# A change to a kernel

A Trainium2 kernel in raw Bass. Each change is traced through the code before it is run; then its result is given, and at the end why.

## The inputs

From the reference program:

~~~python
D_MODEL = 1024
BATCH = 1
SEQ = 256
DEPTH = 2
N_MIXERS = 2
CONV_WIDTH = 3
ATTN_GROUPS = ((128, 1), (512, 4), (2048, 16))
N_GROUPS = len(ATTN_GROUPS)
HEADS_PER_GROUP = 5
HEAD_DIM = 64
ATTN_WIDTH = N_GROUPS * HEADS_PER_GROUP * HEAD_DIM
ROPE_THETA = 10000.0
D_FF = 2816
N_EXPERTS = 8
TOP_K = 2
D_FF_EXPERT = 2816
RMS_EPS = 1e-6
N_EVEN = (DEPTH + 1) // 2
N_ODD = DEPTH // 2
CTX_LEN = 256
GRID_W = 64
N_EVEN_2 = (DEPTH + 1) // 2
N_ODD_2 = DEPTH // 2
EPS = 1e-6
ML_HEADS = 4
ML_DQK = 128
ML_DV = 128
ML_CHUNK = 64
ML_QK_W = ML_HEADS * ML_DQK
ML_W = ML_HEADS * ML_DV
ML_GATES = 4 * ML_HEADS
GLA_HEADS = 4
GLA_DK = 64
GLA_DV = 128
GLA_LR = 16
GLA_TAU = 16.0
GLA_CHUNK = 32
GLA_QK_W = GLA_HEADS * GLA_DK
GLA_W = GLA_HEADS * GLA_DV
MIX_W = ML_W + GLA_W
IN_SIZES = (ML_QK_W, ML_QK_W, ML_W, ML_W, ML_GATES, GLA_QK_W, GLA_QK_W, GLA_W, GLA_W, 2 * GLA_LR)
IN_WIDTH = sum(IN_SIZES)
RW_HEAD = 64
RW_HEADS = D_MODEL // RW_HEAD
RW_DECAY_LR = 64
RW_A_LR = 64
def setup_inputs(seed=0):
    out = dict(first_inputs(seed))
    for name, value in second_inputs(seed + 1).items():
        if name != "x":
            out[name + "_2"] = value
    return out
def setup_inputs(seed=0):
    import zlib
    import numpy as np
    out = dict(_drawn_inputs(seed))
    spreads = {}
    factors = {'ffn_conv_b_2': 6.811,
     'ev_conv_b_2': 33.261,
     'ev_gla_b_2': 4.989,
     'ev_head_g_2': 64.0,
     'rw_w1_2': 8.0,
     'rw_w2_2': 8.0,
     'rw_a0_2': 4.938,
     'rw_a1_2': 5.036,
     'rw_a2_2': 4.935}
    for name, (base, spread) in spreads.items():
        noise = np.random.default_rng([zlib.crc32(name.encode()), seed]).standard_normal(out[name].shape)
        drawn = base * np.exp(spread * noise) if base else spread * noise
        out[name] = jnp.asarray(drawn.astype(out[name].dtype))
    for name, factor in factors.items():
        out[name] = (out[name] * factor).astype(out[name].dtype)
    return out
~~~

## The kernel

This version passes the check below. Parts that the changes do not touch are left out, as marked.

~~~python
import numpy as np
import concourse.bass as bass
from concourse import mybir
F32 = mybir.dt.float32
I32 = mybir.dt.int32
U32 = mybir.dt.uint32
ALU = mybir.AluOpType
ACT = mybir.ActivationFunctionType
AX = mybir.AxisListType
P = 128
D = 1024
KD = D // P
S = 256
T = 2 * S
F = 2816
KF = F // P
# ... lines 17 to 23 left out
LAT = slice(S, T)
CTX = slice(0, S)
GRID_W = 64
# ... lines 27 to 34 left out
    at, out = 0, {}
# ... lines 36 to 46 left out
WIDE = 512
class Signal:
    def __init__(self, nc, name):
        self.sem = nc.alloc_semaphore(name)
        self.base = 0
    def at(self, n):
        return self.base + n
class Share:
    def __init__(self, sem, base):
        self.sem, self.base = sem, base
    def at(self, n):
        return self.base + n
class Link:
    def __init__(self, signal, eng):
        self.s, self.eng, self.n, self.turn, self.per = signal, eng, 0, None, 0
# ... lines 62 to 79 left out
    def close(self):
        self.s.base += self.n
# ... lines 82 to 87 left out
        self.H = sb("H", [P, KD, T])
        self.W = sb("W", [P, 16384])
        self.vec = sb("vec", [P, NVEC])
        self.const = sb("const", [P, NCONST])
# ... lines 92 to 95 left out
        self.ps = nc.alloc_psum_tensor("ps", [P, 8, 512], F32)
# ... lines 97 to 102 left out
        self.hat = sb("hat", [P, 4, P])
        self.reset = sb("reset", [P, 8 * (CH + 1)])
        self.stored = [nc.alloc_semaphore(f"stored_{i}") for i in range(4)]
        self.w_in = [nc.alloc_semaphore(f"weights_in_{i}") for i in range(RING)]
        self.unit = 0
        sig = lambda n: Signal(nc, n)
        self.mm = sig("matmul_done")
# ... lines 110 to 115 left out
        self.dvel = sig("dve_order")
# ... lines 117 to 134 left out
    def v(self, name, i=0, n=1):
        s = VEC[name].start + i
        return self.vec[:, s:s + n]
    def slot(self, u):
        return (self.unit + u) % RING
    def landed(self, u):
        return 16 * ((self.unit + u) // RING + 1)
def weave(units, more, early=0):
    order, v = [(1, i) for i in range(early)], early
# ... lines 144 to 150 left out
    def __init__(self, owner, more=0, seven=0, early=0):
        self.product = {}
        self.units = -(-len(owner) // UT)
        self.order = weave(self.units, more, early)
        self.place = {x: i for i, x in enumerate(self.order)}
        self.unit_done, self.out_done, self.signals, n = [], {}, set(), 0
# ... lines 157 to 172 left out
        self.total = n
    def at(self, u):
        return self.place[0, u]
    def beside(self, u):
        i, last = self.place[0, u] + 1, len(self.order)
        while i < last and self.order[i][0] == 1:
            yield i, self.order[i][1]
            i += 1
# ... lines 181 to 183 left out
def refill(k, sp, unit_done, n_units, turn=None, per=0, total_units=None, ahead=None, first=0):
# ... lines 185 to 194 left out
def gemm(k, pe, n_out, kt, rhs, out, before, signals, first=0, turn=None, rounds=0, plan=None, ada=None, ready=None,
         abreast=1, shared_bank=False, more=None):
    at_first = [o * kt + kk for kk in range(kt) for o in range(abreast)]
    for i in [first + t for t in at_first] + list(range(first + abreast * kt, first + n_out * kt)):
        o, kk = divmod(i - first, kt)
        u, p = divmod(i, UT)
        at = u if plan is None else plan.at(u)
# ... lines 202 to 210 left out
        mm = pe.matmul(out(o), lhsT=k.ring[:, k.slot(at), p * P:(p + 1) * P], rhs=rhs(kk),
                       start=kk == 0 and not (shared_bank and o % 2), stop=kk == kt - 1, skip_group_check=shared_bank)
# ... lines 213 to 218 left out
    def __init__(self, k, groups, c, width, bank, done=None):
        self.k, self.groups, self.c, self.width, self.bank = k, groups, c, width, bank
        self.done = done or k.mm
        self.units = groups * KD // 4
        self.at = 7 if width == 1 else 22
        part = self.at + 32
        first = 0 if width == 1 else 312
# ... lines 226 to 240 left out
class Several:
    def __init__(self, *each):
        self.each = each
        self.units = sum(m.units for m in each)
        self.done = each[0].done if each else None
    def unit(self, pe, place, v):
        for m in self.each:
            if v < m.units:
                return m.unit(pe, place, v)
            v -= m.units
class Filling:
    def __init__(self, k, ada, place):
        self.k, self.ada, self.place, self.given = k, ada, place, 0
        self.done, self.base = ada.done, ada.done.base
        self.done.base += ada.units
# ... lines 256 to 259 left out
    def refill(self, sp, first=0, n=None):
# ... lines 261 to 265 left out
    def wait(self, eng, n=None):
# ... lines 267 to 274 left out
            def unit(u):
                sp.dma_start(k.ring[:, u, :], k.a["weights"][u]).then_inc(k.w_in[u], 16)
            sp.dma_start(k.vec[:, :], k.a["vectors"]).then_inc(vec_in.sem, 16)
            unit(0)
            sp.dma_start(k.X[:, :, LAT], k.a["tokens"][:, :, LAT]).then_inc(k.dma.sem, 16)
# ... lines 280 to 288 left out
        def _(pe):
            pe.wait_ge(k.dvel.sem, 3)
            for v in range(ada.units):
                ada.unit(pe, v, v)
# ... lines 293 to 308 left out
        def _(pool):
            rms.add(pool)
# ... lines 311 to 315 left out
    def __init__(self, k, ada, rows, tail):
        self.k, self.ada, self.rows, self.tail = k, ada, rows, tail
        self.copied, self.turned, self.taken = (k.shared("modulation_" + n, 1) for n in ("copied", "turned", "taken"))
        self.n = ada.width * ada.groups
    def scalar(self, act):
        act.activation(self.rows, self.k.ps[:, self.ada.bank, :], ACT.Copy).then_inc(self.copied.sem, 1)
# ... lines 322 to 332 left out
        link = Link(k.dvel, dve)
# ... lines 334 to 340 left out
        def _(act):
            finish.scalar(act)
        @block.tensor
        def _(pe):
            finish.tensor(pe)
        @block.vector
        def _(dve):
            finish.vector(dve)
def finish1(k, ada, i, rows, late=None):
    def tail(dve, link, columns):
        def add(m, first, n, at):
            link(dve.tensor_tensor(m.rearrange("p (o s h) -> p o s h", s=4, h=1), columns[:, first:first + n],
                                   k.v("mod_b", at, 4 * n).rearrange("p (o s h) -> p o s h", s=4, h=1), ALU.add))
# ... lines 354 to 372 left out
def ada1(k, bank, groups=6, done=None):
    return Modulation(k, groups, 0, 1, bank, done)
def ada2(k, bank, done=None):
# ... lines 376 to 378 left out
    def __init__(self, k, name, blocks, at, squares=KD):
# ... lines 380 to 385 left out
        self.first = True
# ... lines 387 to 409 left out
    def __init__(self, k):
        self.k = k
        self.tiles = [k.W[:, 12288 + S * i:12288 + S * (i + 1)] for i in range(KD)]
        self.squares, self.added, self.sums = (k.shared(f"context_{n}", c) for n, c in (("squares", KD), ("added", KD - 1), ("sums", 1)))
        self.kept = k.sm[:, 420:422]
    def scalar(self, act):
        for i in range(KD):
            act.activation(self.tiles[i], self.k.X[:, i, CTX], ACT.Square).then_inc(self.squares.sem, 1)
# ... lines 418 to 429 left out
    def vector(self, dve):
        dve.wait_ge(self.sums.sem, self.sums.at(1))
        dve.tensor_copy(self.kept, self.k.ps[:, 3, 0:2])
class Beside(Rms):
    def __init__(self, k, cols, sq, total):
        super().__init__(k, "beside", range(cols.start // P, cols.stop // P), 400)
        self.added = k.shared("beside_added", KD - 2)
        n = cols.stop - cols.start
        self.sq, self.total = [x[:, 0:n] for x in sq], total[:, 0:n]
    def square(self, act, o, src):
        if o >= 2:
            act.wait_ge(self.added.sem, self.added.at(max(1, o - 2)))
        act.activation(self.sq[o % 2], src, ACT.Square).then_inc(self.squares.sem, 1)
# ... lines 443 to 459 left out
        self.cols, self.n = cols, n
# ... lines 461 to 465 left out
        at = 2 if o == 0 else o % 2
# ... lines 467 to 502 left out
    def __init__(self, k, cols, scale, shift, rms):
        self.k, self.cols, self.scale, self.shift, self.rms = k, cols, scale, shift, rms
        self.halves = [(h, c) for h, c in enumerate((CTX, LAT)) if c.start >= cols.start and c.stop <= cols.stop]
        self.normed, self.h = k.shared("normed", KD), k.shared("input_ready", KD)
    def tensor(self, pe):
        self.rms.add_tiles(pe)
        self.rms.to_all(pe)
    def vector(self, dve):
        k, cols = self.k, self.cols
        self.rms.invert(dve)
        for i in range(KD):
            dve.tensor_tensor(k.H[:, i, cols], k.X[:, i, cols], k.ps[:, Rms.SPREAD, cols], ALU.mult).then_inc(self.normed.sem, 1)
# ... lines 515 to 522 left out
    def ready(self, eng, i):
        eng.wait_ge(self.h.sem, self.h.at(i + 1))
# ... lines 525 to 528 left out
        self.rms.SPREAD = 7
        self.before, self.Y, self.n = before, Y, cols.stop - cols.start
        self.part, self.changed, self.odd = k.shared("part", KD), k.shared("changed", KD - 3), k.shared("odd_changed", 3)
        self.sums_of_x, self.tail = k.sm[:, 408:412], k.sm[:, 412:416]
    def tensor(self, pe):
        self.before.add_last(pe)
        self.before.to_all(pe)
        self.rms.to_all(pe)
    def vector(self, dve, then=lambda i: None, later=0):
        k, cols, Y, before, rms = self.k, self.cols, self.Y, self.before, self.rms
        own = rms.own
        link = Link(k.dvel, dve)
# ... lines 541 to 548 left out
        both = k.ps[:, Ahead.SUMS, 0:2 * NB].rearrange("p (s b) -> p s b", s=2)
# ... lines 550 to 584 left out
    def pool(self, pool):
        k, cols = self.k, self.cols
        for i in self.BY_POOL:
            pool.wait_ge(self.part.sem, self.part.at(self.PARTS.index(i) + 1))
            pool.tensor_tensor(k.X[:, i, cols], k.X[:, i, cols], self.Y[:, i, 0:self.n], ALU.add).then_inc(self.odd.sem, 1)
# ... lines 590 to 604 left out
        self.before = k.sm[:, 400:404]
        self.six, self.context, self.part = k.sm[:, 402:408], k.sm[:, 420:422], k.sm[:, 416:418]
        self.sums_of_x = k.sm[:, 408:412]
    def tensor(self, pe):
        k, rms = self.k, self.rms
# ... lines 610 to 619 left out
        k, rms, part = self.k, self.rms, self.part
        columns = k.ps[:, Rms.COLUMNS, :]
        link = Link(k.dvel, dve)
        dve.tensor_scalar(rms.r[:, 0:2], self.context, 1.0 / D, EPS, ALU.mult, ALU.add)
        total = self.pairs[0]
# ... lines 625 to 652 left out
        k, rms = self.k, self.rms
# ... lines 654 to 670 left out
    def __init__(self, k, layer, which, cols):
        self.k, self.layer, self.which, self.cols = k, layer, which, cols
        self.g = k.sm[:, 0:16].rearrange("p (t h) -> p t h", h=2)
        self.known = k.shared("gate_known", 1)
        self.halves = [(h, c) for h, c in enumerate((CTX, LAT)) if c.start >= cols.start and c.stop <= cols.stop]
    def vector(self, dve):
        v = 3 * self.which + 2
        dve.tensor_tensor(self.g, self.k.mod2[:, self.layer, v * 8:v * 8 + 8, :],
                          self.k.v("norm_g2", self.layer * 32 + (2 * self.which + 1) * 8, 8).unsqueeze(2).to_broadcast([P, 8, 2]),
                          ALU.mult).then_inc(self.known.sem, 1)
# ... lines 681 to 696 left out
        def _(pe):
            rms.add_tiles(pe)
            rms.to_all(pe)
        @block.scalar
        def _(act):
            rms.take_root(act)
# ... lines 703 to 714 left out
    n_out, h, units = 24, S // 2, 12
# ... lines 716 to 718 left out
    unit_done, out_done, signals, total = p.unit_done, p.out_done, p.signals, p.total
    done = {("C21", 0): 8, ("C12", 0): 8, ("first", 0): 2}
    for n, name in enumerate(("S1", "S3", "S2", "S4")):
        done[name, 1] = n + 1
    for n, name in enumerate(("T1", "T3", "T2", "T4")):
        done[name, 0] = n + 5
# ... lines 725 to 731 left out
    seven = Seven(k, p, k.H[:, :, LAT], S, (n_out + 8) * S, done)
    seven.top = lambda u: Z[:, CONV_ORDER[2 * u], h:S]
    seven.bottom = lambda u: Z[:, CONV_ORDER[2 * u + 1], :]
# ... lines 735 to 738 left out
            sp.dma_start(k.X[:, :, CTX], k.a["tokens"][:, :, CTX]).then_inc(k.dma.sem, 16)
# ... lines 740 to 748 left out
                pe.wait_ge(k.act.sem, k.act.at(done["first", u - 1]))
            def sums_done(u):
                pe.wait_ge(k.dve.sem, k.dve.at(done["S4", u] if u > 1 else done["T4", 0]))
# ... lines 752 to 776 left out
                dve.wait_ge(k.act.sem, k.act.at(done["first", u]))
                dve.wait_ge(k.dve.sem, k.dve.at(done["C12", u]))
# ... lines 779 to 786 left out
            def gated(u):
                outputs(u)
                for i in (2 * u - 16, 2 * u - 15):
                    link.mark(dve.tensor_tensor(tmp[:, i, :], tmp[:, i, :], Z[:, i, :], ALU.mult))
# ... lines 791 to 807 left out
def stage_out_residual(k, x, gate, rms, finishes, context=None):
    nc = k.nc
    unit_done, out_done, signals, total = plan([i // KD for i in range(8 * KD)])
    with nc.Block() as block:
        @block.sync
        def _(sp):
            refill(k, sp, unit_done, U_SQ)
# ... lines 815 to 840 left out
        def _(pool):
            if context:
                context.pool(pool)
            rms.add(pool)
# ... lines 845 to 848 left out
    P1, P6, P7, P5, P2, P4, P3 = range(1, 8)
    FIRST, SEVENTH, FIFTH, SIXTH = 0, 1, 2, 3
    def __init__(self, k, plan, B, n, at, done):
        self.k, self.plan, self.h, self.done = k, plan, n // 2, done
        h = self.h
        self.B = lambda a, b: B[:, 4 * a - 4:4 * a, h * b - h:h * b]
# ... lines 855 to 858 left out
        self.T = [None] + [take(4 * h).rearrange("p (k t) -> p k t", k=4) for _ in range(4)]
        self.S = [take(4 * WIDE).rearrange("p (s n) -> p s n", s=4) for _ in range(2)]
# ... lines 861 to 864 left out
    def quarter(self, u):
        w = self.k.ring[:, self.k.slot(self.plan.at(u)), :]
        return lambda a, b: w[:, WIDE * (2 * a + b - 3):WIDE * (2 * a + b - 2)]
    def bank(self, b):
        return self.k.ps[:, b, 0:self.h]
    def product_done(self, eng, u, n):
        eng.wait_ge(self.k.mm.sem, self.k.mm.at(self.plan.product[u] + n))
# ... lines 872 to 896 left out
    def copy_first(self, act, u):
        self.product_done(act, u, self.P1)
        act.activation(self.x1[u % 2], self.bank(self.FIRST), ACT.Copy).then_inc(self.k.act.sem, 1)
# ... lines 900 to 967 left out
        def _(sp):
            refill(k, sp, unit_done, len(p.order))
# ... lines 970 to 982 left out
            def before_down(o):
                pe.wait_ge(k.dve.sem, k.dve.at(dves if o < 4 else dves + o - 3))
                if o == 7:
                    finish.tensor(pe)
# ... lines 987 to 1013 left out
        def _(pool):
            rms.add(pool)
# ... lines 1016 to 1069 left out
        def _(sp):
            sp.dma_start(pos, k.a["positions"]).then_inc(k.dma.sem, 16)
            refill(k, sp, unit_done, 12)
# ... lines 1073 to 1127 left out
        def _(sp):
            sp.dma_start(mask, k.a["attn_mask"]).then_inc(k.dma.sem, 16)
            fill.refill(sp, 0, 12)
            sp.wait_ge(k.dma.sem, k.dma.at(16))
# ... lines 1132 to 1140 left out
        def _(act):
            act.activation(sin, sin, ACT.Sin).then_inc(k.act.sem, 1)
            act.activation(cos, cos, ACT.Sin).then_inc(k.act.sem, 1)
# ... lines 1144 to 1166 left out
        def _(sp):
            fill.refill(sp, 12, 12)
# ... lines 1169 to 1207 left out
        def _(sp):
            fill.refill(sp, 24)
# ... lines 1210 to 1321 left out
        def _(sp):
            sp.dma_start(k.W[:, 8192:8192 + 4 * S], k.a["scan_mask"]).then_inc(k.dma.sem, 16)
# ... lines 1324 to 1349 left out
        def _(pool):
            pool.iota(moe.columns.bitcast(I32), pattern=[[1, 2 * P]], base=0,
                      channel_multiplier=0).then_inc(k.pool.sem, 1)
# ... lines 1353 to 1542 left out
def stage_experts(k, moe, gate):
# ... lines 1544 to 1556 left out
    with nc.Block() as block:
# ... lines 1558 to 1569 left out
        def _(pe):
# ... lines 1571 to 1611 left out
            for g in range(groups):
                for c in range(CHUNKS):
                    for half in range(2):
                        w = {}
                        for r in ((0, 1, 2), (2, 0, 1))[half]:
# ... lines 1617 to 1623 left out
                            for kk in range(4):
# ... lines 1625 to 1627 left out
                                for e, first, n, at in ROUNDS[r]:
                                    mm = pe.matmul(ps[at:at + n, r, :], lhsT=moe.Hg[:, kt, FIRST * e + first:FIRST * e + first + n],
                                                   rhs=w[e][:, kk * WIDE:(kk + 1) * WIDE], start=kt == 0, stop=kt == KD - 1,
                                                   skip_group_check=True)
# ... lines 1632 to 1641 left out
                for u in range(KF // 2):
                    w = [weights(g, KF + u, e) for e in range(4)]
                    wait(pe, "a", nth(g, u, 2) + 1)
                    for r in ((0, 1, 2), (2, 0, 1))[u % 2]:
                        for f in (2 * u, 2 * u + 1):
                            for half in range(2):
# ... lines 1648 to 1650 left out
                                for e, first, n, to in ROUNDS[r]:
                                    mm = pe.matmul(ps[to:to + n, 3 - 3 * half + r, :], lhsT=moe.A[:, f, r, to:to + n],
                                                   rhs=w[e][:, at:at + 512], start=f == 0, stop=f == KF - 1,
                                                   skip_group_check=True)
# ... lines 1655 to 1688 left out
        def _(dve):
# ... lines 1690 to 1697 left out
            def gated(g):
# ... lines 1699 to 1712 left out
            def take(g, o):
                wait(dve, "given", KD * g + o + 1)
                x = k.X[:, o, LAT]
                dve.scalar_tensor_tensor(x, ps[:, 3 + o % 2, 0:S], gate(o), x, ALU.mult, ALU.add).then_inc(sem["x"].sem, 1)
# ... lines 1717 to 1743 left out
class SecondSlots:
    def __init__(self, k, moe, gate, unit0):
        self.k, self.moe, self.gate, self.unit0 = k, moe, gate, unit0
        self.uses = [len(range(s, EXPERT_UNITS, 4)) for s in range(4)]
        self.side = k.W[:, 8192:16384].rearrange("p (s n) -> p s n", s=4)
    def landed(self, eng, u, t):
        eng.wait_ge(self.k.side_in[u % 4], t * (16 * self.uses[u % 4]) + 16 * (u // 4 + 1))
    def slot(self, t):
        k = self.k
        return Slot(k, self.moe, t, k.mm2, k.act2, k.dve2, lambda u: self.side[:, u % 4, :], lambda eng, u: self.landed(eng, u, t))
    def turns(self, eng, body, last=lambda: None):
        n = eng.value_load(self.moe.n_over[0:1, 0:1], min_val=0, max_val=5)
        with eng.If(n > 0):
            with eng.Fori(0, n) as t:
                body(t)
                eng.wait_ge(self.k.dve2.sem, self.slot(t).value(self.k.dve2, DVE_SLOT))
                last()
    def sync(self, sp):
        k = self.k
        def body(t):
            first = sp.value_load(self.moe.over_unit[0:1, bass.ds(t, 1)], min_val=0, max_val=GROUP_UNITS + 3)
            for u in range(EXPERT_UNITS):
                if u >= 4:
                    sp.wait_ge(k.mm2.sem, self.slot(t).value(k.mm2, MM_UNIT[u - 4]))
# ... lines 1768 to 1770 left out
    def tensor(self, pe):
        self.turns(pe, lambda t: self.slot(t).tensor(pe))
    def scalar(self, act):
        self.turns(act, lambda t: self.slot(t).scalar(act))
    def vector(self, dve):
        self.turns(dve, lambda t: self.slot(t).vector(
            dve, dve.value_load(self.moe.over[0:1, bass.ds(t, 1)], min_val=0, max_val=2 * NE - 1), self.gate))
class Square:
    def __init__(self, k, cols, Y, gate, rms):
        self.k, self.cols, self.Y, self.gate, self.rms = k, cols, Y, gate, rms
        self.n = cols.stop - cols.start
        self.unit_done, self.out_done, self.signals, self.total = plan([i // KD for i in range(8 * KD)])
    def vector(self, dve):
        k = self.k
        link = Link(k.dvel, dve)
        for o in range(KD - 1):
            dve.wait_ge(k.act.sem, k.act.at(o + 1))
            self.rms.cross(dve, link, o, self.Y)
        link.close()
    def scalar(self, act, out, done=lambda o: o):
        k = self.k
        for o in range(8):
            act.wait_ge(k.mm.sem, k.mm.at(self.out_done[done(o)]))
            self.rms.square(act, o, out(o))
            self.gate.out(act, self.Y, o, out(o)).then_inc(k.act.sem, 1)
    def end(self):
        k = self.k
# ... lines 1798 to 1815 stand in the diff
        dve.wait_ge(k.act.sem, k.act.at(f + 1))
        dve.tensor_tensor(A[:, f, :], k.ps[:, (2 * f + 1) % 4, 0:n], conv[:, f % 2, 0:n],
                          ALU.mult).then_inc(k.dve.sem, 1)
    with nc.Block() as block:
        @block.sync
        def _(sp):
            refill(k, sp, unit_done, len(p.order))
        @block.tensor
        def _(pe):
            pre.tensor(pe)
            def before(o):
                if o >= 4:
# ... lines 1828 to 1845 stand in the diff
            gate.vector(dve)
# ... lines 1847 to 1871 stand in the diff
                        ins.then_inc(k.dve.sem, 1)
# ... lines 1873 to 1884 stand in the diff
            rms.add(pool)
        @block.scalar
        def _(act):
            pre.scalar(act)
            for f in range(KF):
                act.wait_ge(k.dve.sem, k.dve.at(conv_done(f)))
                act.activation(conv[:, f % 2, 0:n], conv[:, f % 2, 0:n], ACT.Gelu_apprx_tanh).then_inc(k.act.sem, 1)
            for o in range(8):
                act.wait_ge(k.mm.sem, k.mm.at(out_done[down0 + o]))
                if o == 0:
# ... lines 1895 to 1906 stand in the diff
def up_done(f):
    return 2 * f + 3 if f < KF - 1 else 2 * KF
class Even:
    def __init__(self, k):
        W = k.W
# ... lines 1912 to 1914 left out
        self.gate = t(6144, 8)
# ... lines 1916 to 1918 left out
        self.C = [[W[:, 14864:15376], W[:, 15376:15888]], [k.hat[:, :, :].rearrange("p a b -> p (a b)"), k.reset[:, 0:T]]]
# ... lines 1920 to 1924 left out
        self.rows, self.w2, self.I, self.F, self.e, self.B = (self.gate[:, i, :] for i in range(6))
        self.L = [[free(0), free(1)], [free(2), free(3)]]
def stage_even_project(k, ev, pre, slots):
    nc = k.nc
    n_out = 21
    owner = [i // KD for i in range(n_out * KD)]
    unit_done, out_done, signals, total = plan(owner)
# ... lines 1932 to 1936 left out
    conv = range(1, 9)
# ... lines 1938 to 1941 left out
    with nc.Block() as block:
# ... lines 1943 to 1949 left out
        def _(pe):
# ... lines 1951 to 1957 left out
            def before(o):
                if o == 4:
                    pe.wait_ge(sem["rows"], 1)
                elif 5 <= o < 13:
                    pe.wait_ge(sem["conv"], o - 4)
# ... lines 1963 to 1982 left out
            for u in range(m_units):
                pe.wait_ge(k.w_in[k.slot(U_EV + u)], k.landed(U_EV + u))
# ... lines 1985 to 1998 left out
        def _(dve):
            order = [0]
# ... lines 2001 to 2143 left out
def stage_even_mix(k, ev, done, square):
# ... lines 2145 to 2172 left out
    with nc.Block() as block:
# ... lines 2174 to 2348 left out
        def _(act):
            def decay(n):
                j, l, z = steps[n]
                C, E, D = ev.C[j][z], mx.E[n % 2], mx.D[n % 2]
# ... lines 2353 to 2469 left out
        def _(pool):
# ... lines 2471 to 2481 left out
            def scale(i):
# ... lines 2483 to 2493 left out
        def _(dve):
# ... lines 2495 to 2499 left out
            def initial(j):
                dve.wait_ge(sem["gram"], j + 1)
                for h in range(2):
                    bank = (5 + h) if j == 0 else (7, 3)[h]
# ... lines 2504 to 2521 left out
            def place(n):
# ... lines 2523 to 2546 left out
            def normalise(u):
                h, z = divmod(u, 2)
                dve.wait_ge(sem["av"], u + 1)
                both = ps[:, 2:4, 0:258].rearrange("p a (t c) -> p a t c", t=2)
# ... lines 2551 to 2575 left out
            def gated(i):
                dve.wait_ge(sem["turned"], i + 1)
                o = order[i]
                dve.scalar_tensor_tensor(ev.gate[:, o, :], ps[:, i % 2, :], k.v("headg", o), ev.gate[:, o, :],
                                         ALU.mult, ALU.mult).then_inc(sem["gated"], 1)
# ... lines 2581 to 2614 left out
    square.end()
# ... lines 2616 to 2620 left out
def block2_even(k, slots):
    both = slice(0, T)
# ... lines 2623 to 2625 left out
    Y = k.W[:, 11264:15360].rearrange("p (o t) -> p o t", o=KD)
    free = halves_of(k.W[:, 15360:16384])
    tiles = lambda x: ([x(i) for i in range(3)], [x(i) for i in range(3, 6)])
    beside_square = tiles(lambda i: k.W[:, (3 + i) * T:(4 + i) * T])
    rms = Ahead(k, both, halves_of(k.W[:, 0:2 * T]), k.W[:, 2 * T:3 * T], *beside_square)
    stage_even_mix(k, ev, done, Square(k, both, Y, Gate(k, 0, 0, both), rms))
    ada = ada2(k, 6)
# ... lines 2633 to 2639 stand in the diff
def first_low(k):
    return k.W[:, LOW:LOW + 512]
def stage_rwkv_project(k, pre):
    nc = k.nc
    XX = k.W[:, 0:4096].rearrange("p (o t) -> p o t", o=KD)
    XB = [k.W[:, 4096 * (b + 1):4096 * (b + 2)].rearrange("p (o t) -> p o t", o=KD) for b in range(2)]
    out = k.W[:, 12288:14336].rearrange("p (o t) -> p o t", o=4)
    owner = [i // KD for i in range(27 * KD)]
    unit_done, out_done, signals, total = plan(owner)
    last = [7, 15, 23, 24, 25, 26]
    tokens = lambda n: LAT if n in (0, 5) else slice(0, T)
    rows = S // GRID_W
    place = lambda o: k.ps[:, o // 2, (o % 2) * S:(o % 2) * S + S]
    turned, shifted = k.shared("turned", KD), k.shared("shifted", 2 * KD)
    with nc.Block() as block:
        @block.sync
        def _(sp):
            refill(k, sp, unit_done, 14, ahead=14)
            sp.wait_ge(k.mm.sem, k.mm.at(out_done[last[1]]))
            sp.dma_start(first_low(k), k.a["rw_tiles"][0]).then_inc(k.low_in[0], 16)
        @block.tensor
        def _(pe):
            pre.tensor(pe)
            for n in range(6):
# ... lines 2664 to 2668 left out
                if n == 0:
                    gemm(k, pe, KD, KD, lambda kk: XB[0][:, kk, LAT], place, before, signals, abreast=KD, shared_bank=True,
                         ready=lambda eng, kk: eng.wait_ge(k.dve.sem, k.dve.at(kk + 1)))
# ... lines 2672 to 2675 left out
        def _(dve):
            def shift(i):
                quarter = i // 2
# ... lines 2679 to 2683 left out
                xg, hg = (y[:, LAT].rearrange("p (r c) -> p r c", r=rows) for y in (x, h))
# ... lines 2685 to 2699 left out
            for n in range(1, 6):
                if n >= 2:
                    dve.wait_ge(k.mm.sem, k.mm.at(out_done[last[n - 2]]))
# ... lines 2703 to 2705 left out
        def _(pool):
            pre.pool(pool)
        @block.scalar
        def _(act):
            def then(i):
                pre.ready(act, i)
                act.activation(XX[:, i, :], k.H[:, i, :], ACT.Copy, scale=-1.0).then_inc(turned.sem, 1)
            pre.scalar(act, then)
            for o in range(24):
                act.wait_ge(k.mm.sem, k.mm.at(out_done[o | 1 if o < KD else o]))
# ... lines 2716 to 2718 left out
                act.activation(out[:, o % 4, c], place(o) if o < KD else k.ps[:, o % 4, c], ACT.Copy).then_inc(k.act.sem, 1)
                act.wait_ge(k.act.sem, k.act.at(o + 1))
                act.dma_start(k.a["rkv"][o % 8, :, o // 8, c], out[:, o % 4, c]).then_inc(k.stored[o % 4], 16)
            for o, f in ((24, ACT.Tanh), (25, ACT.Copy)):
                act.wait_ge(k.mm.sem, k.mm.at(out_done[o]))
                act.activation(k.X[:, 2 * (o - 24):2 * (o - 24) + 2, CTX],
                               k.ps[:, o % 4, :].rearrange("p (a t) -> p a t", a=2), f).then_inc(k.act.sem, 1)
            act.wait_ge(k.mm.sem, k.mm.at(out_done[26]))
            act.activation(k.X[:, 5, CTX], k.ps[:, 2, LAT], ACT.Sigmoid).then_inc(k.act.sem, 1)
# ... lines 2728 to 2733 left out
class Scan:
    TILES = 8
    SA, U, Y = (3, 4), (5, 6), 7
    def __init__(self, k):
# ... lines 2738 to 2794 left out
def stage_rwkv(k, square):
# ... lines 2796 to 2798 left out
    E = float(np.exp(-0.5))
# ... lines 2800 to 2808 left out
    LOW_BANK = ((2, 0, 1), (2, 2, 2))
    GRAM, TOK = ((2, 0), (1, 2)), ((1, 2, 0), (0, 1, 2))
# ... lines 2811 to 2820 left out
    with nc.Block() as block:
# ... lines 2822 to 3258 left out
        def _(dve):
# ... lines 3260 to 3268 left out
            order = [0]
# ... lines 3270 to 3339 left out
            for j in range(TILES):
                s, q, n = j - 1, j - 2, j + 1
                ahead, behind = inside(n), inside(q)
# ... lines 3343 to 3396 left out
            square.gate.vector(dve)
# ... lines 3398 to 3405 left out
            square.vector(dve)
    square.end()
def block2_rwkv(k, pre):
    stage_rwkv_project(k, pre)
    Y = k.W[:, 11264:15360].rearrange("p (o t) -> p o t", o=KD)
    free = halves_of(k.W[:, 15360:16384])
    tiles = lambda x: ([x(i) for i in range(3)], [x(i) for i in range(3, 6)])
    beside_square = tiles(lambda i: k.W[:, (3 + i) * T:(4 + i) * T])
    rms = Ahead(k, LAT, halves_of(k.W[:, 0:2 * T]), k.W[:, 2 * T:3 * T], *beside_square)
# ... lines 3415 to 3421 stand in the diff
    first, second, third, fourth = ada1(k, 6, 4), ada1(k, 6, 8), ada1(k, 6), ada1(k, 7, done=k.between)
    fifth = ada2(k, 6, done=k.between)
    beside = lambda at: Beside(k, LAT, halves_of(k.W[:, at:at + 2 * T]), k.W[:, at + 2 * T:at + 3 * T])
    rms = beside(10240)
    stage_start(k, first, rms)
    finish_alone(k, finish1(k, first, 0, k.W[:, 0:WIDE]))
    x = stage_conv_in(k, second, norm1(k, 0, rms))
    finish = finish1(k, second, 1, k.W[:, 0:WIDE], late=0)
    rms = beside(10240)
    stage_out_residual(k, x, gate(0), rms, [finish])
    pre, rms = norm1(k, 1, rms), beside(6144)
    stage_swiglu(k, 1, third, pre, rms, finish1(k, third, 2, k.W[:, 15360:15360 + WIDE]))
    stage_attention(k, norm1(k, 2, rms), Several(fourth, fifth))
    rms = beside(10240)
    finishes = [finish1(k, fourth, 3, k.W[:, 0:WIDE]), finish2(k, fifth, 0, k.W[:, WIDE:2 * WIDE])]
    context = ContextSums(k)
    stage_out_residual(k, k.H[:, :, LAT], gate(2), rms, finishes, context)
# ... lines 3439 to 3465 left out
def woven(own, *more, early=0):
    more = np.concatenate(more)
# ... lines 3468 to 3486 left out
def layout(i):
# ... lines 3488 to 3494 left out
    for g in range(NE // 4):
        e = slice(4 * g, 4 * g + 4)
        up = np.stack([i["moe_w_gate"][0, e], i["moe_w_up"][0, e]], axis=2)
        up = up.reshape(4, 2, 4, P, 2, F // S, S).transpose(5, 1, 0, 3, 2, 4, 6)
# ... lines 3499 to 3519 left out
    rows, bias = np.zeros((D, P), np.float32), np.zeros((P, 1), np.float32)
# ... lines 3521 to 3526 left out
    up = lambda l: np.split(i["ffn_w_up_2"][l], 2, axis=1)
# ... lines 3528 to 3577 left out
def kernel(**inputs):
# ... lines 3579 to 3583 left out
    aps = {n: nc.dram_tensor(n, a.shape, mybir.dt.from_np(a.dtype), kind="ExternalInput").ap() for n, a in arrays.items()}
    aps["out"] = nc.dram_tensor("out", (P, KD, S), F32, kind="ExternalOutput").ap()
# ... lines 3586 to 3589 left out
~~~

## The check

Each version is built for the chip and then run in the instruction-level simulator with its race detector on. The run must end, and the outputs must be finite and agree with the reference within bounds. A version can fail by a data race, a semaphore race, a deadlock, NaN or inf, wrong values, a read of memory that it has not written, or a refusal by the build. The simulator fills memory that was never written with NaN and refuses most reads of bytes that still belong to an earlier tile.

## Change 1, to the kernel above

~~~diff
--- before.py
+++ after.py
@@ -1798,18 +1798,15 @@
         k.mm.base += self.total
         k.act.base += 8
         k.unit += U_SQ
-def stage_conv_ffn(k, layer, cols, Y, ada, pre, rms, finish=None, ahead=True):
+def stage_last_ffn(k, Y, pre, rms):
     nc = k.nc
-    n = cols.stop - cols.start
-    both = n == T
+    layer, cols, n = 1, LAT, S
     A = k.W[:, 0:KF * n].rearrange("p (o t) -> p o t", o=KF)
     conv = k.W[:, 15360:15360 + 2 * T].rearrange("p (b t) -> p b t", b=2)
     owner = [t // KD for t in range(2 * KF * KD)] + [2 * KF + t // KF for t in range(KD * KF)]
-    p = Plan(owner, ada.units, early=min(KD, ada.units))
+    p = Plan(owner)
     unit_done, out_done, signals, total = p.unit_done, p.out_done, p.signals, p.total
     down0 = 2 * KF
-    lat0 = n - S
-    rows = S // GRID_W
     gate = Gate(k, layer, 1, cols)
     def up(dve, f):
         dve.wait_ge(k.mm.sem, k.mm.at(out_done[2 * f + 1]))
@@ -1828,18 +1825,13 @@
                     f = o // 2 - 2
                     pe.wait_ge(k.dve.sem, k.dve.at(conv_done(f) if o % 2 == 0 else up_done(f)))
             gemm(k, pe, down0, KD, lambda kk: k.H[:, kk, cols], lambda o: k.ps[:, o % 4, 0:n], before, signals,
-                 plan=p, ada=ada, ready=pre.ready, abreast=2,
-                 more=(lambda kk: ada.unit(pe, p.place[1, kk], kk)) if ada.units else None)
+                 ready=pre.ready, abreast=2)
             def before_down(o):
                 pe.wait_ge(k.dve.sem, k.dve.at(down0))
                 if o >= 4:
                     pe.wait_ge(k.act.sem, k.act.at(KF + o - 3))
-                if o == 7 and finish:
-                    finish.tensor(pe)
             gemm(k, pe, 8, KF, lambda kk: A[:, kk, :], lambda o: k.ps[:, o % 4, 0:n], before_down,
-                 signals, first=down0 * KD, plan=p, ada=ada)
-            if ahead:
-                rms.add_totals(pe)
+                 signals, first=down0 * KD)
         @block.vector
         def _(dve):
             pre.vector(dve)
@@ -1847,25 +1839,14 @@
             link = Link(k.dvel, dve)
             for f in range(KF):
                 y, x = conv[:, f % 2, 0:n], k.ps[:, (2 * f) % 4, 0:n]
-                w = lambda a, b: k.v("fcw", layer * 9 * KF + (3 * a + b) * KF + f)
+                w = lambda j: k.v("fcw", layer * 9 * KF + j * KF + f)
                 dve.wait_ge(k.mm.sem, k.mm.at(out_done[2 * f]))
                 if f >= 2:
                     dve.wait_ge(k.dve.sem, k.dve.at(up_done(f - 2)))
-                link(dve.tensor_scalar(y, x, w(1, 1), k.v("fcb", layer * KF + f), ALU.mult, ALU.add))
-                taps = []
-                if both:
-                    taps += [(y[:, 1:S], x[:, 0:S - 1], w(1, 0)), (y[:, 0:S - 1], x[:, 1:S], w(1, 2))]
-                yg = y[:, lat0:n].rearrange("p (r c) -> p r c", r=rows)
-                xg = x[:, lat0:n].rearrange("p (r c) -> p r c", r=rows)
-                for dr in (-1, 0, 1):
-                    for dc in (-1, 0, 1):
-                        if dr == 0 and dc == 0:
-                            continue
-                        r0, r1 = max(0, -dr), rows - max(0, dr)
-                        c0, c1 = max(0, -dc), GRID_W - max(0, dc)
-                        taps.append((yg[:, r0:r1, c0:c1], xg[:, r0 + dr:r1 + dr, c0 + dc:c1 + dc], w(dr + 1, dc + 1)))
-                for j, (yo, xo, ww) in enumerate(taps):
-                    ins = dve.scalar_tensor_tensor(yo, xo, ww, yo, ALU.mult, ALU.add)
+                link(dve.tensor_scalar(y, x, w(4), k.v("fcb", layer * KF + f), ALU.mult, ALU.add))
+                taps = [*latent_taps(y, x)]
+                for j, (yo, xo, at) in enumerate(taps):
+                    ins = dve.scalar_tensor_tensor(yo, xo, w(at), yo, ALU.mult, ALU.add)
                     if j < len(taps) - 1:
                         link(ins)
                     else:
@@ -1873,12 +1854,7 @@
                 if f > 0:
                     up(dve, f - 1)
             up(dve, KF - 1)
-            for o in range(KD - 1 if ahead else 0):
-                dve.wait_ge(k.act.sem, k.act.at(KF + o + 1))
-                rms.cross(dve, link, o, Y)
             link.close()
-            if finish:
-                finish.vector(dve)
         @block.gpsimd
         def _(pool):
             pre.pool(pool)
@@ -1895,12 +1871,278 @@
                     act.wait_ge(k.dve.sem, k.dve.at(2 * KF))
                 rms.square(act, o, k.ps[:, o % 4, 0:n])
                 gate.out(act, Y, o, k.ps[:, o % 4, 0:n]).then_inc(k.act.sem, 1)
-                if o == 5 and finish:
+    k.mm.base += total
+    k.act.base += KF + 8
+    k.dve.base += 2 * KF
+    k.unit += len(p.order)
+class Halved(Seven):
+    SIXTH = 4
+    BANKS = ((3, 0, 1), (2, 5, 7))
+    def __init__(self, k, plan, done):
+        self.k, self.plan, self.h, self.done = k, plan, S, done
+        h = S
+        self.B = lambda a, b: k.H[:, 4 * a - 4:4 * a, h * b - h:h * b]
+        tokens = lambda at: k.W[:, at:at + 4 * h].rearrange("p (k t) -> p k t", k=4)
+        self.T = [None, tokens(11264), tokens(12288), self.B(1, 2), tokens(13312)]
+        levels = k.const[:, 3 * P:17 * P]
+        self.S2, self.S3, self.S4 = (levels[:, i * WIDE:(i + 1) * WIDE] for i in range(3))
+        self.x1 = levels[:, 3 * WIDE:3 * WIDE + h]
+        hat = k.hat[:, :, :].rearrange("p a b -> p (a b)")
+        self.u2, self.u3 = hat[:, 0:h], hat[:, h:2 * h]
+        self.c12 = k.reset[:, 0:h]
+        self.up = [k.W[:, 14336 + i * T:14336 + (i + 1) * T] for i in range(2)]
+    def first(self, u):
+        return self.bank(self.BANKS[u % 2][0])
+    def seventh(self, u):
+        return self.bank(self.BANKS[u % 2][1])
+    def fifth(self, u):
+        return self.bank(self.BANKS[u % 2][2])
+    def made(self, eng, name, u):
+        eng.wait_ge(self.k.dve.sem, self.k.dve.at(self.done[name, u]))
+    def products(self, pe, u):
+        k, T, B = self.k, self.T, self.B
+        A = self.quarter(u)
+        place = self.plan.at(u)
+        def product(a, b, out, start, stop):
+            for kk in range(4):
+                mm = pe.matmul(out, lhsT=a[:, kk * P:(kk + 1) * P], rhs=b[:, kk, :], start=start and kk == 0,
+                               stop=stop and kk == 3, skip_group_check=True)
+            mm.then_inc(k.mm.sem, 1)
+        pe.wait_ge(k.w_in[k.slot(place)], k.landed(place))
+        if u >= 3:
+            self.made(pe, "context", u - 2)
+        product(A(1, 1), B(1, 1), self.first(u), True, False)
+        self.made(pe, "S2", u)
+        product(self.S2, T[2], self.bank(self.SIXTH), True, True)
+        if u == 1:
+            self.made(pe, "T3", 0)
+        elif u == 2:
+            self.made(pe, "latents", 0)
+        else:
+            self.made(pe, "C21", u - 2)
+        product(self.S3, T[3], self.seventh(u), True, False)
+        if u == 2:
+            self.made(pe, "A", 0)
+        elif u >= 3:
+            self.made(pe, "C12", u - 2)
+        product(A(2, 1), T[1], self.fifth(u), True, False)
+        pe.wait_ge(k.act.sem, k.act.at(self.done["x1", u]))
+        product(A(1, 2), B(2, 1), self.first(u), False, True)
+        self.made(pe, "U3", u)
+        product(A(2, 2), T[4], self.seventh(u), False, True)
+        self.made(pe, "C22", u)
+        self.made(pe, "S4", u)
+        product(self.S4, B(2, 2), self.fifth(u), False, True)
+    def tokens(self, dve):
+        k, T, B = self.k, self.T, self.B
+        dve.tensor_tensor(T[1], B(1, 2), B(1, 1), ALU.subtract).then_inc(k.dve.sem, 1)
+        self.made(dve, "T1", 0)
+        dve.tensor_tensor(T[2], B(2, 2), T[1], ALU.subtract).then_inc(k.dve.sem, 1)
+        self.made(dve, "T2", 0)
+        dve.tensor_tensor(T[4], B(2, 1), T[2], ALU.subtract).then_inc(k.dve.sem, 1)
+    def over_first(self, dve):
+        dve.tensor_tensor(self.T[3], self.B(2, 2), self.B(1, 2), ALU.subtract).then_inc(self.k.dve.sem, 1)
+    def first_sums(self, dve, u):
+        k, A = self.k, self.quarter(u)
+        place = self.plan.at(u)
+        dve.wait_ge(k.w_in[k.slot(place)], k.landed(place))
+        dve.tensor_tensor(self.S3, A(1, 1), A(2, 1), ALU.subtract).then_inc(k.dve.sem, 1)
+        dve.tensor_tensor(A(2, 1), A(2, 1), A(2, 2), ALU.add).then_inc(k.dve.sem, 1)
+    def second_sum(self, dve, u):
+        A = self.quarter(u)
+        self.made(dve, "S1", u)
+        dve.tensor_tensor(self.S2, A(2, 1), A(1, 1), ALU.subtract).then_inc(self.k.dve.sem, 1)
+    def fourth_sum(self, dve, u):
+        self.made(dve, "S2", u)
+        dve.tensor_tensor(self.S4, self.quarter(u)(1, 2), self.S2, ALU.subtract).then_inc(self.k.dve.sem, 1)
+    def copy_first(self, act, u):
+        self.product_done(act, u, self.P1)
+        if u > 1:
+            self.made(act, "U2", u - 1)
+        act.activation(self.x1, self.first(u), ACT.Copy).then_inc(self.k.act.sem, 1)
+    def second_and_third(self, dve, u):
+        k = self.k
+        self.product_done(dve, u, self.P6)
+        dve.wait_ge(k.act.sem, k.act.at(self.done["x1", u]))
+        dve.tensor_tensor(self.u2, self.bank(self.SIXTH), self.x1, ALU.add).then_inc(k.dve.sem, 1)
+        self.product_done(dve, u, self.P7)
+        self.made(dve, "U2", u)
+        dve.tensor_tensor(self.u3, self.seventh(u), self.u2, ALU.add).then_inc(k.dve.sem, 1)
+    def up_latents(self, dve, u):
+        self.product_done(dve, u, self.P5)
+        self.made(dve, "U3", u)
+        dve.tensor_tensor(self.up[u % 2][:, LAT], self.fifth(u), self.u3, ALU.add).then_inc(self.k.dve.sem, 1)
+    def up_context(self, dve, u):
+        self.product_done(dve, u, self.P4)
+        dve.tensor_tensor(self.up[u % 2][:, CTX], self.seventh(u), self.u2, ALU.add).then_inc(self.k.dve.sem, 1)
+    def latents(self, dve, u):
+        self.product_done(dve, u, self.P3)
+        dve.tensor_tensor(self.c12, self.fifth(u), self.u2, ALU.add).then_inc(self.k.dve.sem, 1)
+def latent_taps(y, x):
+    rows = S // GRID_W
+    yg, xg = (t.rearrange("p (r c) -> p r c", r=rows) for t in (y, x))
+    for dr in (-1, 0, 1):
+        for dc in (-1, 0, 1):
+            if dr == 0 and dc == 0:
+                continue
+            r0, r1 = max(0, -dr), rows - max(0, dr)
+            c0, c1 = max(0, -dc), GRID_W - max(0, dc)
+            yield yg[:, r0:r1, c0:c1], xg[:, r0 + dr:r1 + dr, c0 + dc:c1 + dc], 3 * (dr + 1) + dc + 1
+def context_taps(y, x):
+    return (y[:, 1:S], x[:, 0:S - 1], 3), (y[:, 0:S - 1], x[:, 1:S], 5)
+def stage_both_ffn(k, Y, ada, pre, rms, finish):
+    nc = k.nc
+    layer, cols = 0, slice(0, T)
+    A = k.W[:, 0:KF * T].rearrange("p (o t) -> p o t", o=KF)
+    conv = k.W[:, 15360:15360 + 2 * T].rearrange("p (b t) -> p b t", b=2)
+    owner = [t // KD for t in range(2 * KF * KD)] + [2 * KF + t // KF for t in range(KD * KF)]
+    p = Plan(owner, ada.units, seven=KF, early=KD)
+    unit_done, out_done, signals, total = p.unit_done, p.out_done, p.signals, p.total
+    down0 = 2 * KF
+    gate = Gate(k, layer, 1, cols)
+    tap = lambda f, j: k.v("fcw", layer * 9 * KF + j * KF + f)
+    center, bias = (lambda f: tap(f, 4)), (lambda f: k.v("fcb", layer * KF + f))
+    by_dve = [("S3", 1), ("S1", 1), ("S2", 1), ("S4", 1), ("T1", 0), ("T2", 0), ("T4", 0), ("T3", 0)]
+    by_act = [("center", 0)]
+    for u in range(1, KF):
+        if u > 1:
+            by_dve += [("C12", u - 1), ("S4", u)]
+            by_act += [("center", u - 1)]
+        by_dve += [("latents", u - 1), ("U2", u), ("U3", u)]
+        if u + 1 < KF:
+            by_dve += [("S3", u + 1), ("S1", u + 1)]
+        by_dve += [("C22", u)] + [("S2", u + 1)] * (u + 1 < KF) + [("context", u), ("A", u - 1), ("C21", u)]
+        by_act += [("x1", u), ("gelu", u - 1), ("context_center", u)]
+    by_dve += [("C12", KF - 1), ("latents", KF - 1), ("A", KF - 1)]
+    by_act += [("center", KF - 1), ("gelu", KF - 1)]
+    done = {x: n + 1 for by in (by_dve, by_act) for n, x in enumerate(by)}
+    dves, acts = len(by_dve), len(by_act)
+    seven = Halved(k, p, done)
+    with nc.Block() as block:
+        @block.sync
+        def _(sp):
+            refill(k, sp, unit_done, len(p.order))
+        @block.tensor
+        def _(pe):
+            pre.tensor(pe)
+            gemm(k, pe, 2, KD, lambda kk: k.H[:, kk, cols], lambda o: k.ps[:, o, :], lambda o: None, signals,
+                 plan=p, ada=ada, ready=pre.ready, abreast=2, more=lambda kk: ada.unit(pe, p.place[1, kk], kk))
+            for u in range(1, KF):
+                seven.products(pe, u)
+                for place, v in p.beside(u):
+                    ada.unit(pe, place, v)
+            def before_down(o):
+                if o == 0:
+                    seven.made(pe, "C21", KF - 2)
+                elif o < 4:
+                    seven.made(pe, "A", KF - 1)
+                else:
+                    pe.wait_ge(k.act.sem, k.act.at(acts + o - 3))
+                if o == 7:
+                    finish.tensor(pe)
+            gemm(k, pe, 8, KF, lambda kk: A[:, kk, :], lambda o: k.ps[:, o % 4, :], before_down, signals,
+                 first=down0 * KD, plan=p, ada=ada, ready=lambda eng, kk: seven.made(eng, "A", kk))
+            rms.add_totals(pe)
+        @block.vector
+        def _(dve):
+            link = Link(k.dvel, dve)
+            def taps(name, f, each):
+                for j, (yo, xo, w) in enumerate(each):
+                    ins = dve.scalar_tensor_tensor(yo, xo, tap(f, w), yo, ALU.mult, ALU.add)
+                    if j < len(each) - 1:
+                        link(ins)
+                    else:
+                        ins.then_inc(k.dve.sem, 1)
+            def first_taps():
+                dve.wait_ge(k.act.sem, k.act.at(done["center", 0]))
+                y, x = conv[:, 0, :], k.ps[:, 0, :]
+                taps("latents", 0, [*context_taps(y, x), *latent_taps(y[:, LAT], x[:, LAT])])
+            def of_context(f):
+                dve.wait_ge(k.act.sem, k.act.at(done["context_center", f]))
+                taps("context", f, context_taps(conv[:, f % 2, :], seven.first(f)))
+            def of_latents(f):
+                dve.wait_ge(k.act.sem, k.act.at(done["center", f]))
+                taps("latents", f, [*latent_taps(conv[:, f % 2, LAT], seven.c12)])
+            def gated(f):
+                dve.wait_ge(k.act.sem, k.act.at(done["gelu", f]))
+                if f:
+                    seven.made(dve, "C21", f)
+                up = seven.up[f % 2] if f else k.ps[:, 1, :]
+                dve.tensor_tensor(A[:, f, :], up, conv[:, f % 2, :], ALU.mult).then_inc(k.dve.sem, 1)
+            pre.vector(dve)
+            gate.vector(dve)
+            seven.first_sums(dve, 1)
+            seven.second_sum(dve, 1)
+            seven.fourth_sum(dve, 1)
+            pre.ready(dve, KD - 1)
+            seven.tokens(dve)
+            dve.wait_ge(k.mm.sem, k.mm.at(out_done[1]))
+            seven.over_first(dve)
+            for u in range(1, KF):
+                if u > 1:
+                    seven.latents(dve, u - 1)
+                    seven.fourth_sum(dve, u)
+                    of_latents(u - 1)
+                else:
+                    first_taps()
+                seven.second_and_third(dve, u)
+                if u + 1 < KF:
+                    seven.first_sums(dve, u + 1)
+                seven.up_latents(dve, u)
+                if u + 1 < KF:
+                    seven.second_sum(dve, u + 1)
+                of_context(u)
+                gated(u - 1)
+                seven.up_context(dve, u)
+            seven.latents(dve, KF - 1)
+            of_latents(KF - 1)
+            gated(KF - 1)
+            for o in range(KD - 1):
+                dve.wait_ge(k.act.sem, k.act.at(acts + o + 1))
+                rms.cross(dve, link, o, Y)
+            link.close()
+            finish.vector(dve)
+        @block.gpsimd
+        def _(pool):
+            pre.pool(pool)
+            rms.add(pool)
+        @block.scalar
+        def _(act):
+            def centered(f, out, src):
+                act.activation(out, src, ACT.Identity, scale=center(f), bias=bias(f)).then_inc(k.act.sem, 1)
+            def gelu(f):
+                seven.made(act, "latents", f)
+                y = conv[:, f % 2, :]
+                act.activation(y, y, ACT.Gelu_apprx_tanh).then_inc(k.act.sem, 1)
+            def latents_centered(f):
+                seven.made(act, "C12", f)
+                centered(f, conv[:, f % 2, LAT], seven.c12)
+            pre.scalar(act)
+            act.wait_ge(k.mm.sem, k.mm.at(out_done[0]))
+            centered(0, conv[:, 0, :], k.ps[:, 0, :])
+            for u in range(1, KF):
+                if u > 1:
+                    latents_centered(u - 1)
+                seven.copy_first(act, u)
+                gelu(u - 1)
+                seven.product_done(act, u, seven.P2)
+                if u > 1:
+                    seven.made(act, "A", u - 2)
+                centered(u, conv[:, u % 2, CTX], seven.first(u))
+            latents_centered(KF - 1)
+            gelu(KF - 1)
+            for o in range(8):
+                act.wait_ge(k.mm.sem, k.mm.at(out_done[down0 + o]))
+                if o == 0:
+                    act.wait_ge(k.dve.sem, k.dve.at(dves))
+                rms.square(act, o, k.ps[:, o % 4, :])
+                gate.out(act, Y, o, k.ps[:, o % 4, :]).then_inc(k.act.sem, 1)
+                if o == 5:
                     act.wait_ge(k.mm.sem, k.mm.at(unit_done[p.place[1, ada.units - 1]]))
                     finish.scalar(act)
     k.mm.base += total
-    k.act.base += KF + 8
-    k.dve.base += 2 * KF
+    k.act.base += acts + 8
+    k.dve.base += dves
     k.unit += len(p.order)
 def conv_done(f):
     return 1 if f == 0 else 2 * f
@@ -2633,7 +2875,7 @@
     pre = AfterY(k, both, *parts2(k, 0, 1), rms, Y)
     beside_ffn = tiles(lambda i: k.H[:, 1 + i, :])
     rms = Ahead(k, both, free, k.hat[:, :, :].rearrange("p a b -> p (a b)"), *beside_ffn)
-    stage_conv_ffn(k, 0, both, Y, ada, pre, rms, finish2(k, ada, 1, k.H[:, 0, :]))
+    stage_both_ffn(k, Y, ada, pre, rms, finish2(k, ada, 1, k.H[:, 0, :]))
     return AfterY(k, both, *parts2(k, 1, 0), rms, Y)
 RW_ORDER = (0, 2, 3, 1, 4, 5)
 LOW = 14336
@@ -3415,7 +3657,7 @@
     stage_rwkv(k, Square(k, LAT, Y, Gate(k, 1, 0, LAT), rms))
     pre = AfterY(k, LAT, *parts2(k, 1, 1), rms, Y)
     rms = Beside(k, LAT, free, k.hat[:, :, :].rearrange("p a b -> p (a b)"))
-    stage_conv_ffn(k, 1, LAT, Y, Several(), pre, rms, ahead=False)
+    stage_last_ffn(k, Y, pre, rms)
     stage_last(k, Y, rms)
 def block1(k):
     gate = lambda i: (lambda o: k.mod1[:, i, 16 + o:17 + o])
~~~

### Trace

1. The diff, hunk by hunk.
- `stage_conv_ffn` becomes `stage_last_ffn`: constants `LAT, S, 1`, no ada, no finish, no ahead; taps come from `latent_taps`. Buffers `A`, `conv` and banks 0 to 3 stay.
- `Halved(Seven)` is new: token sums in `W[11264:14336]`, `T[3]` in `H`, weight sums and `x1` in `const[3P:17P]`, `u2`/`u3` in `hat`, `c12` in `reset`, `up` in `W[14336:15360]`. Banks are (3,0,1) for even u, (2,5,7) for odd u, and 4 for the sixth product. Semaphores: `mm`, `dve`, `act`, and `w_in` for the weights.
- `latent_taps` and `context_taps` are new generators of shifted views.
- `stage_both_ffn` is new, with `by_dve`/`by_act` numbering each increment.
- The two call sites take the new names.

2. Last-layer stage. Does it keep its meaning? With `ahead=False`, `Several()` and `finish=None` the old branches were off: `both` was false, `lat0` was 0, and `ada.units` was 0. `w(4)` equals the old `w(1, 1)` index 3+1, and the tap index `3 * (dr + 1) + dc + 1` equals the old `3a + b`. `Plan(owner)` defaults to early 0. The walk `[*latent_taps(y, x)]` gives the same 8 taps. Nothing moves here.

3. Space in the new stage. `A` is 22*512 = 11264 columns of W. `tokens` takes 11264, 12288 and 13312, 1024 columns each, to 14336; `up` runs to 15360; `conv` fills 15360 to 16384. The total is exactly 16384. `levels` is 14*128 = 1792 = 3*512 + 256. `hat` gives 512 columns for `u2` and `u3`. The views are disjoint.

4. `Y` also lives in `W[11264:15360]`, and `pre` reads it on DVE and on Pool (`self.Y[:, i, 0:self.n]`). Can `tokens` overwrite it early? The write follows `pre.ready(dve, KD - 1)`, which needs eight `h` increments; each normalised slice comes from a changed X slice, Pool's ones included as far as the printed lines show. The exact wait on `odd` is in left-out lines.

5. Numbering on `k.dve`. By code, before the loop: `first_sums(1)` gives S3=1, S1=2; `second_sum` S2=3; `fourth_sum` S4=4; `tokens` T1=5, T2=6, T4=7; `over_first` T3=8. The list `[("S3", 1), ("S1", 1), ("S2", 1), ("S4", 1), ("T1", 0), ("T2", 0), ("T4", 0), ("T3", 0)]` agrees. Trip u=1: latents 0 = 9, U2=10, U3=11, S3(2)=12, S1(2)=13, C22(1)=14, S2(2)=15, context 1 = 16, A 0 = 17, C21(1)=18. Trip u=2: C12(1)=19, S4(2)=20, latents 1 = 21, and so on. The last trip u=21 drops S3, S1 and S2 of 22 in both places; the tail is C12, latents and A of 21. The list matches the calls.

6. `k.act`: center 0, then x1(1), gelu 0, context_center 1, center 1, x1(2). The code issues `latents_centered(u - 1)`, `copy_first`, `gelu(u - 1)`, `centered(u, ...)` in that order. It matches too.

7. Now each product's operands on PE, trip u=1. P1 reads `A(1, 1)`, covered by `pe.wait_ge(k.w_in[...], k.landed(place))`, and `B(1, 1)`, which the opening gemm awaited through `ready=pre.ready`. `first_sums` only reads `A(1, 1)` and overwrites `A(2, 1)`.

8. P6, trip u=1: `self.made(pe, "S2", u)` followed by `product(self.S2, T[2], self.bank(self.SIXTH), True, True)`. The wait is for `k.dve` at 3. That covers `S2`. But the moving operand is `T[2]`, `W[12288:13312]`, and its writer is `dve.tensor_tensor(T[2], B(2, 2), T[1], ALU.subtract)`, whose increment is number 6. Does something earlier on PE imply 6? The opening gemm has `before` as `lambda o: None` and waits only on `h`, weights and ada units. The `h` wait needs ACT's eight writes; DVE begins `tokens` only after that same eighth increment, so `h` gives no order with T2. The first PE wait on a token sum is `self.made(pe, "T3", 0)`, value 8, and that stands after P6.

9. Could the reverse chain cover it? DVE's `dve.wait_ge(k.mm.sem, k.mm.at(out_done[1]))` makes DVE wait for PE, comes after `tokens`, and orders only `over_first` and what follows it on DVE. The ring refill waits on matmul units, as `refill(k, sp, unit_done, ...)` indicates, not on T2. The ada units' left-out lines cannot be read here, but they are handed only `pe`, a place and an index, and `Modulation` holds no reference to `done`. Engines order themselves only through semaphores, as the Trainium skill's architecture page states. So the PE read of `T[2]` and DVE's write of it are unordered at u=1.

10. How real is it on a schedule? After `h` reaches 8, DVE runs T1 and then T2, each 1024 fp32 elements with two SBUF tensors; the skill's VectorE page gives `(N+151)/0.96` ns, about 1.2 µs each. PE in that time runs the gemm's last matmuls, possibly an ada unit, and P1's four matmuls. Either may come first; an early P6 reads old `Y` bytes, which are finite. A race detector needs only the missing order.

11. Other token operands. P7 reads `T[3]`, after T3=8. P5 reads `T[1]` (5) and P5's `A(2, 1)` sum S1 (2), both below 8. P4 reads `T[4]` (7) after U3. P3 reads `S4` after its own wait. From u=2, S2(2)=15 exceeds 6, so only trip 1 is exposed.

12. Reuse of single buffers. `S3(u+1)` is written after `product_done(P7)`; `S2(u+1)` after P5, which follows P6; `S4(u)` after P3 of u-1. `x1` waits on U2(u-1). `c12` is rewritten at `latents(u)`, after of_latents(u-1), which followed ACT's center. These hold.

13. Banks. `first(u)` waits on context u-2; bank 4 is freed because S2(u) follows U2(u-1); `seventh(2)` in bank 0 waits on latents 0, and `fifth(2)` in bank 1 on A 0; later trips wait on C21 and C12 of u-2. P2 waits on x1, P4 on U3, P3 on C22, so no accumulate meets a reader. Each DVE add that reads a bank has one PSUM input. The down phase takes bank 0 after C21(20) and the others after A(21). ACT writes `Y` after `dves`. No second fault appears.

14. Weighing: every space, count and bank check holds, while P6 of trip 1 reads `T[2]` with a wait that reaches only 3 where 6 is needed. The absence of order is there on every schedule; wrong values would need a particular timing. The forecast is a data race on `W[12288:13312]` between PE and DVE.

Verdict before the run: it fails with a data race (chance of passing: 8 in 100).

### Result

The version failed with a data race.

~~~text
RaceCondition: Single-core race (core 0)
READ(W) without proper synchronization with prior op WRITE(W) which is DVE instruction #1220, but this READ is only synchronized with DVE instructions through #1217.
Prior Instruction I-14212 : DVE TensorTensor wait:S[dve_done]>=402 out=[dt.float32@W_set+12288:[[16384, 128], [1, 1024]]] in=[dt.float32@H_set+2304:[[4096, 128], [512, 4], [1, 256]], dt.float32@W_set+11264:[[16384, 128], [1, 1024]]] op=AluOpType.subtract  update:S[dve_done]++1
Current Instruction I-13059 :  PE Matmult wait:S[dve_done]>=400 out=[dt.float32@ps_set+2048:[[4096, 128], [1, 256]]] in=[dt.float32@W_set+12288:[[16384, 128], [1, 256]], dt.float32@const_set+384:[[2336, 128], [1, 128]]] start_tensor_calc=True stop_tensor_calc=False tile_size=(128, 128) tile_position=(0, 0) 
~~~

## Trying a fix

Step 8 found it: `I-13059` is P6 of trip 1, its `dve_done>=400` is S2 (3), and `I-14212`, DVE #1220, is T2 (6), three past #1217. P6 must also await T2. Other token operands already stand behind T3 (8).

~~~diff
--- before.py
+++ after.py
@@ -1914,4 +1914,6 @@
         product(A(1, 1), B(1, 1), self.first(u), True, False)
         self.made(pe, "S2", u)
+        if u == 1:
+            self.made(pe, "T2", 0)
         product(self.S2, T[2], self.bank(self.SIXTH), True, True)
         if u == 1:
~~~

The added wait holds P6 of trip 1 until count 6, T2's own increment, so the read of `W[12288:13312]` follows its write. T2 depends on the normalised slices, not on P6, so no cycle arises; no increment or place changes. Later trips wait for S2 at 15 or more. The remaining risk is a second fault hidden behind this one, in left-out lines such as the bank and constant uses; the printed waits show none. Chance of passing: 85 in 100.

The patched version passed the check.

The pass confirms that awaiting T2 closes the race and that no second fault was hidden behind it in the check; the patched version was not run on a chip. It cures the fault. At u=1 the kept S2 wait is redundant, since count 6 includes 3, but it adds no order. Only an overlap of P6 with S4, T1 and T2, which was never safe, is given up. One wait for T2 in its place would also serve.

## Why change 1 failed

The deciding rule is that of the Trainium skill's architecture page: engines run in parallel and order themselves only through semaphores, so a counted wait covers the increments up to its value and nothing issued later. Before the change this stage had no token sums: its up products read `k.H` directly, under `ready=pre.ready`. On a chip PE could read old bytes of that region and give wrong sums (not run).

The trace in hindsight. Step 8 decided it. The counts of steps 5 and 11 and the space total of step 3 hold when recounted. Two clauses are false as written. Step 1 calls `context_taps` a generator, but it returns a tuple; only `latent_taps` yields. `taps` calls `len(each)`, so `context_taps(...)` can be passed as it is, while `latent_taps(...)` is first unpacked into a list. This does not touch the forecast. Step 9 says that `Modulation` holds no reference to `done`, but its constructor sets `self.done = done or k.mm`, a signal and not the stage's numbering dict; it also keeps `k`, so this clause alone did not rule out a wait on `k.dve` there. Step 9 also leaned on left-out lines for the ada units and the refill; the message settles that nothing there orders the pair. Step 4 left the wait on `odd` open; the patched version's pass settles it for the check. In the failing run T2 came before P6, as the message shows; step 10's other order, with P6 first, is not run. Step 13 expected no second fault, and the pass agrees.

To carry over. When one engine consumes two operands made by another under a single counted wait, number both producers in issue order and check that the wait reaches the later one, above all on the first trip, where one-time operands are still being made.
